# A change to a kernel

A Trainium2 kernel in Tile. Each change is traced through the code before it is run; then its result is given, and at the end why.

## The inputs

From the reference program:

~~~python
D_MODEL = 1024
BATCH = 1
SEQ = 1024
DEPTH = 1
CHUNK = 64
N_META = 16
Q_BLOCK = 128
N_PAD = Q_BLOCK - N_META
PREFIX = N_PAD + N_META
MIX_WIDTH = D_MODEL
RET_HEADS = 4
RET_DV = (MIX_WIDTH // 2) // RET_HEADS
RET_DK = RET_DV // 2
FOX_HEADS = 8
FOX_DH = (MIX_WIDTH // 2) // FOX_HEADS
D_FF = 2816
CONV_W = 3
ROPE_BASE = 10000.0
EPS = 1e-6
NEG = -1e30
RET_QK = RET_HEADS * RET_DK
RET_V = RET_HEADS * RET_DV
FOX_W = FOX_HEADS * FOX_DH
SPLIT_POINTS = (RET_QK, 2 * RET_QK, 2 * RET_QK + RET_V, 2 * RET_QK + 2 * RET_V,
                2 * RET_QK + 2 * RET_V + FOX_W, 2 * RET_QK + 2 * RET_V + 2 * FOX_W,
                2 * RET_QK + 2 * RET_V + 3 * FOX_W)
IN_WIDTH = 2 * RET_QK + 2 * RET_V + 3 * FOX_W + FOX_HEADS
kernel_name = "hymba_retention_fox_convffn_block"
_drawn_inputs = setup_inputs
def setup_inputs(seed: int = 0) -> dict:
    key = jax.random.key(seed)
    ks = jax.random.split(key, 13)
    f32 = jnp.float32
    return {
        "x": jax.random.normal(ks[0], (BATCH, SEQ, D_MODEL), f32),
        "meta_tokens": jax.random.normal(ks[1], (N_META, D_MODEL), f32),
        "attn_norm_g": 1.0 + 0.02 * jax.random.normal(ks[2], (DEPTH, D_MODEL), f32),
        "w_in": jax.random.normal(ks[3], (DEPTH, D_MODEL, IN_WIDTH), f32) * D_MODEL ** -0.5,
        "fox_forget_b": jax.random.uniform(ks[4], (DEPTH, FOX_HEADS), f32, 1.0, 5.0),
        "ret_norm_g": 1.0 + 0.02 * jax.random.normal(ks[5], (DEPTH, RET_V), f32),
        "w_out": jax.random.normal(ks[6], (DEPTH, MIX_WIDTH, D_MODEL), f32) * MIX_WIDTH ** -0.5,
        "ffn_norm_g": 1.0 + 0.02 * jax.random.normal(ks[7], (DEPTH, D_MODEL), f32),
        "w_up": jax.random.normal(ks[8], (DEPTH, D_MODEL, 2 * D_FF), f32) * D_MODEL ** -0.5,
        "conv_w": jax.random.normal(ks[9], (DEPTH, CONV_W, D_FF), f32) * CONV_W ** -0.5,
        "conv_b": 0.02 * jax.random.normal(ks[10], (DEPTH, D_FF), f32),
        "w_down": jax.random.normal(ks[11], (DEPTH, D_FF, D_MODEL), f32) * D_FF ** -0.5,
        "final_norm_g": 1.0 + 0.02 * jax.random.normal(ks[12], (D_MODEL,), f32),
    }
def setup_inputs(seed=0):
    import zlib
    import numpy as np
    out = dict(_drawn_inputs(seed))
    spreads = {}
    factors = {'attn_norm_g': 2.919,
     'ret_norm_g': 6.514,
     'ffn_norm_g': 4.136,
     'conv_b': 6.086,
     'final_norm_g': 2.891}
    for name, (base, spread) in spreads.items():
        noise = np.random.default_rng([zlib.crc32(name.encode()), seed]).standard_normal(out[name].shape)
        drawn = base * np.exp(spread * noise) if base else spread * noise
        out[name] = __import__('jax').numpy.asarray(drawn.astype(out[name].dtype))
    for name, factor in factors.items():
        out[name] = (out[name] * factor).astype(out[name].dtype)
    return out
~~~

## The kernel

This version passes the check below. Parts that the changes do not touch are left out, as marked.

~~~python
from contextlib import ExitStack, nullcontext
import numpy as np
import concourse.bass as bass
import concourse.tile as tile
from concourse import mybir
from concourse.bass import bass_isa
from concourse._compat import with_exitstack
F32 = mybir.dt.float32
F32R = mybir.dt.float32r
AF = mybir.ActivationFunctionType
ALU = mybir.AluOpType
PSUM = bass.MemoryType.PSUM
DRAM = bass.MemoryType.DRAM
P = 128
NM = 16
NF = 1024
NT = NM + NF
Q0 = 14
NQ = NT - Q0
KT = 8
NH_R = 4
NH_F = 8
NFT = 22
EPS = 1e-6
NEG = -1e30
CH_Q = [(0, 342), (342, 342), (684, 342)]
CX_T = [(0, 272), (272, 256), (528, 256), (784, 256)]
CX_Q = [(0, 258), (258, 256), (514, 256), (770, 256)]
TT = [(0, NM)] + [(NM + P * j, P) for j in range(8)]
KTILES = [(P * j, min(P, NT - P * j)) for j in range(9)]
S_AG, S_FG, S_LG, S_RG = 0, 8, 16, 24
S_CW, S_CB, S_FB, S_END = 28, 94, 116, 124
FX = {}
# ... lines 34 to 41 left out
RVW = [520, 512]
CHUNKS = [(14, 242), (256, 256), (512, 256), (768, 272)]
CW = 272
XG = [0, NM + 256, NM+512, NM+768, NT]
XT = [0, 3, 5, 7, 9]
RVE = "dve"
GL = [0, 0, 1, 1]
W1 = [1, 1, 1, 1, 1, 1, 1, 1]
XB = 4
RV = 3
LW = [[max(0, q + n - max(q, P * j)) for j in range(9) if P * j < q + n] for q, n in CHUNKS]
GRP = 2
NATIVE = (2, 3)
NA = 6
NB_ = 0
RB = 2
AHEAD = 1
ND = CHUNKS[3][0] - Q0
GP = 3
WARM = 9
WAB = 2
W0P = 3
NM_ = 2
SCALE = [[], [], [0, 1], [4, 5]]
SC6 = 1
SCP = 0
FIN = 1
FCH = [(0, 512), (512, 256), (768, 256)]
SUME = [255, 0, 0]
OUTE = [127, 8, 66]
@with_exitstack
def tile_hymba_block(ctx, tc, xt, xn, wrv0, wrv1, wft, wout, wup, wdn, small, cst, rope, dtab, out):
    nc = tc.nc
    act, dve, pool, pe, sp = nc.scalar, nc.vector, nc.gpsimd, nc.tensor, nc.sync
    def f(t):
        return t.bitcast(F32)
    def mk(es, name, bufs=1, **kw):
        return es.enter_context(tc.tile_pool(name=name, bufs=bufs, reuse_waits="tile", **kw))
    cp = mk(ctx, "const")
    dr = ctx.enter_context(tc.tile_pool(name="dram", bufs=1, space=DRAM))
# ... lines 82 to 86 left out
    mix_d = [dr.tile([P, NQ], F32, name=f"mix{k}") for k in range(KT)]
    def bank(pl):
        n = names[id(pl)]
        return pl.tile([P, 512], F32, tag=n, name=n)
    sm = cp.tile([P, S_END], F32, name="sm")
    idf = cp.tile([P, P], F32, name="idf")
    idr = cp.tile([P, P], F32R, name="idr")
    ones = cp.tile([P, 1], F32, name="ones")
    epsc = cp.tile([P, 1], F32, name="epsc")
    msk = cp.tile([P, P], F32R, name="msk")
    c_d = dr.tile([3, 9 * NH_F * P], F32, name="c_d")
    rts = [cp.tile([P, 9], F32, name=f"rts{i}") for i in range(len(XG) - 1)]
    r9 = cp.tile([P, 9], F32, name="r9")
    rT = cp.tile([9, P], F32, name="rT")
    def split(hi, lo, src, eng_lo):
        act.copy(hi, src)
        eng_lo.tensor_tensor(lo, src, f(hi), op=ALU.subtract)
    def rstd(d, n, src, scale, pl):
        pc, fc = (104, 10) if n == NT else (114, 9)
        ps = bank(pl)
        for c in range(fc):
            pe.matmul(ps[:pc, c:c + 1], lhsT=src[:, c::fc], rhs=ones, start=True, stop=True)
        r = cp.tile([P, 10], F32, tag="rst", name="rst", bufs=2)
        act.activation(r[:pc, :fc], ps[:pc, :fc], AF.Sqrt, bias=epsc[:pc], scale=scale)
        dve.reciprocal(r[:pc, :fc], r[:pc, :fc])
        sp.dma_start(d.rearrange("o (p c) -> (o p) c", c=fc), r[:pc, :fc])
# ... lines 113 to 115 left out
    def xbuf(ci, name):
        return xp.tile([P, KT * 272 if ci == 0 else 2 * NQ], F32R, tag="x0" if ci == 0 else "xc", name=name,
                       bufs=2 if ci == 0 else 6)
    xc = [[xbuf(ci, f"x{e}{ci}")[:, :KT * (b - a)].rearrange("p (k n) -> p k n", k=KT) for e in "hl"]
          for ci, (a, b) in enumerate(zip(XG, XG[1:]))]
    def X(e, k, a, n):
        ci = max(i for i in range(4) if XG[i] <= a)
        return xc[ci][e][:, k, a - XG[ci]:a - XG[ci] + n]
    wb = ExitStack()
    wf = mk(wb, "wf", 2)
    rb = wf.tile([P, NT], F32, name="rb", bufs=1)
    wge = ExitStack()
    wg = mk(wge, "wg", 2)
    def stage(nm, dt=F32):
        return sp_.tile([P, NT], dt, tag="st", name=nm)
    def load_ft(name, eng_lo, after=None):
        off = FX[name]
        hs, ls = [], []
        for half in range(2):
            raw = wf.tile([P, 512], F32, tag="raw", name="f_raw", bufs=RB)
            with tc.issue_after(after.ins) if after is not None else nullcontext():
                sp.dma_start(raw, wft[:, off + half * 512:off + (half + 1) * 512])
            h = wg.tile([P, 4, P], F32R, tag="fh", name="f_hi")
            l = wg.tile([P, 4, P], F32R, tag="fl", name="f_lo")
# ... lines 140 to 142 left out
        return hs, ls
    def proj_t(unit, chunks, t0):
        hs, ls = unit
        pss = []
        for a, n in chunks:
            pss.append(bank(pj)[:, :n])
            for k in range(KT):
                w_h, w_l = hs[k // 4][:, k % 4, :], ls[k // 4][:, k % 4, :]
                for i, (w_, e) in enumerate(((w_h, 0), (w_h, 1), (w_l, 0))):
                    pe.matmul(pss[-1], lhsT=w_, rhs=X(e, k, t0 + a, n),
                              start=(k == 0 and i == 0), stop=(k == KT - 1 and i == 2))
            yield pss[-1], (a, n)
    def proj_n(wt, k, ps, t0, c0, w):
        w_h, w_l = wt[k]
        x_h, x_l = X(0, k, t0, P), X(1, k, t0, P)
        pe.matmul(ps[:, :w], lhsT=x_h, rhs=w_h[:, c0:c0 + w], start=(k == 0), stop=False)
        pe.matmul(ps[:, :w], lhsT=x_h, rhs=w_l[:, c0:c0 + w], start=False, stop=False)
        pe.matmul(ps[:, :w], lhsT=x_l, rhs=w_h[:, c0:c0 + w], start=False, stop=(k == KT - 1))
    def load_rv(p, wr, pool_, k):
        w = RVW[p]
        raw = pool_.tile([P, 520], F32, tag="raw", name="rv_raw", bufs=RV)
        sp.dma_start(raw[:, :w], (wrv0, wrv1)[p][:, k * w:(k + 1) * w])
        h = wr.tile([P, 520], F32R, tag="rh", name="rv_hi", bufs=8)
        l = wr.tile([P, 520], F32R, tag="rl", name="rv_lo", bufs=8)
        split(h[:, :w], l[:, :w], raw[:, :w], (dve if RVE == "dve" or (RVE == "mix" and k % 2) else pool) if p == 0 else (dve, pool)[W1[k]])
        return h, l
    def forget_gates(bb, z):
        n = 9 * NH_F
        zf = z.rearrange("p a b -> p (a b)")
        t1, t2, t3, t4 = [bb.tile([P, n], F32, tag=f"fg{i}", name=f"fg{i}") for i in range(4)]
# ... lines 173 to 185 left out
        tri = bb.tile([P, 2 * P], F32, tag="tri", name="tri")
# ... lines 187 to 190 left out
        cs = bb.tile([P, n], F32, tag="fg3", name="cs")
        cp_ = bb.tile([P, n], F32, tag="fg1", name="cp")
# ... lines 193 to 199 left out
        ct = bb.tile([P, 2 * P], F32, tag="tri", name="ct")
        for i in range(3):
            c_ = bb.tile([P, n], F32R, tag="fg0", name="cpc")
# ... lines 203 to 209 left out
    def head_sum(h, rs_, sq, c_):
        pool.partition_all_reduce(rs_, sq, P, bass_isa.ReduceOp.add)
        sp.dma_start(ro_d[h][:, c_], rs_[0:1, :])
    def head_rstd(h):
        r = cp.tile([P, 10], F32, tag="rst", name="rst", bufs=2)
        ro2 = ro_d[h].rearrange("o (p c) -> (o p) c", c=9)
        sp.dma_start(r[:114, :9], ro2)
        act.activation(r[:114, :9], r[:114, :9], AF.Sqrt, bias=epsc[:114], scale=1.0 / P)
        dve.reciprocal(r[:114, :9], r[:114, :9])
        sp.dma_start(ro2, r[:114, :9])
    def retention(p, wt, ps_first):
        rw = RVW[p] - 256
        ots = [gp.tile([P, NQ], F32, tag="g", name="ot") for _ in range(2)]
        dts = []
        for s in range(2):
            dt = bk.tile([P, 514], F32, tag="dt", name="dt", bufs=2)
            sp.dma_start(dt, dtab[2 * p + s])
            dts.append(dt)
        rss = [bb.tile([P, P], F32, tag="rs", name="rs", bufs=2) for _ in range(2)]
        r2s = [None, None]
        if p == 0:
            z = bk.tile([P, 9, NH_F], F32, tag="z", name="z")
            pool.memset(z, 200.0)
        ev = [0]
        for b in range(4):
# ... lines 235 to 241 left out
            for j in js:
                t0, r = TT[j]
                tb = bk.tile([P, 384], F32, tag="ropet", name="ropet", bufs=3)
                sp.dma_start(tb[:r], rope[p, :r, j * 384:(j + 1) * 384])
                if ps_first is not None and b == 0:
                    ps = ps_first[0][j]
                else:
# ... lines 249 to 251 left out
                y = bk.tile([P, 4, 2, 32], F32, tag="ry", name="ry", bufs=2)
# ... lines 253 to 258 left out
                t1 = bk.tile([P, 4, 2, 32], F32, tag="rt1", name="rt1", bufs=2)
                t2 = bk.tile([P, 4, 2, 32], F32, tag="rt2", name="rt2", bufs=2)
# ... lines 261 to 265 left out
                nq = bk.tile([P, 384], F32R, tag="nq", name="nq", bufs=4)
                nk = bk.tile([P, 4, 64], F32R, tag="nk", name="nk", bufs=5)
# ... lines 268 to 275 left out
            for nm in ("ka", "qa", "ql", "kb", "qb"):
                if nm != "ql":
                    ops[nm] = bk.tile([P, CW], F32R, tag=nm, name=nm, bufs=2)
                def src(j, r):
                    nkf = nks[j].rearrange("p a b -> p (a b)")
                    return {"ka": nkf[:r, 0:P], "kb": nkf[:r, P:256], "qa": nqs[j][:r, 0:P],
                            "qb": nqs[j][:r, P:256], "ql": nqs[j][:r, 256:384]}[nm]
# ... lines 283 to 294 left out
            for j in js:
                t0, r = TT[j]
                if ps_first is not None and b == 0:
                    ps = ps_first[1][j]
                else:
# ... lines 300 to 302 left out
                vn = bk.tile([P, 2, 2, P], F32R, tag="vn", name="vn", bufs=5)
# ... lines 304 to 309 left out
            for s in range(2):
# ... lines 311 to 315 left out
                for (j, q_) in keys:
# ... lines 317 to 322 left out
                    sf = bb.tile([P, 258], F32, tag="sf", name="sf", bufs=2)
                    sh = bb.tile([P, 258], F32R, tag="sh", name="sh", bufs=3)
                    sl = bb.tile([P, 258], F32R, tag="sl", name="sl", bufs=3)
# ... lines 326 to 346 left out
                if b < 3:
# ... lines 348 to 353 left out
                    R = rss[s]
                    tmp = bb.tile([P, P], F32, tag="rtmp", name="rtmp", bufs=1)
# ... lines 356 to 363 left out
                    r2 = bb.tile([P, P], F32R, tag=f"r2{s}", name="r2", bufs=2)
# ... lines 365 to 369 left out
        def fin():
            for s in range(2):
                h = 2 * p + s
                sq = bb.tile([P, NQ], F32, tag="rsq", name="rsq") if p == 0 else stage("rsq")[:, :NQ]
# ... lines 374 to 377 left out
                else:
                    for hf in range(2):
                        c_ = slice(hf * NQ // 2, (hf + 1) * NQ // 2)
                        rs_ = bb.tile([P, NQ // 2], F32, tag="rss", name="rss")
# ... lines 382 to 391 left out
    qz = [[bk.tile([P, CW], F32R, name=f"qz{i}{s}") for s in range(2)] for i in range(2)]
# ... lines 393 to 395 left out
    warm = cp.tile([P, 1], F32, name="warm")
# ... lines 397 to 399 left out
    XW = max(b - a for a, b in zip(XG, XG[1:]))
    lx = []
    wt0 = []
    zt = xsp.tile([P, 640], F32R, name="zt")
# ... lines 404 to 413 left out
    def load_x(k, gi):
        c0, c1 = XG[gi], XG[gi + 1]
        n = c1 - c0
        xs = xsp.tile([P, XW], F32, tag="xs", name="xs", bufs=XB)[:, :n]
        lx.append(sp.dma_start(xs, xt[:, k * NT + c0:k * NT + c1]))
        if gi == 0:
            wt0.append(load_rv(0, wr, xsp, k))
        g = sm[:, S_AG + k:S_AG + k + 1]
        act.activation(xc[gi][0][:, k, :], xs, AF.Copy, scale=g)
        dve.scalar_tensor_tensor(xc[gi][1][:, k, :], xs, g, f(xc[gi][0])[:, k, :], op0=ALU.mult, op1=ALU.subtract)
    def rt_cols(gi):
        tiles = TT[XT[gi]:XT[gi + 1]]
        n = len(tiles)
        r_ = rts[gi][:, XT[gi]:XT[gi] + n]
        for i, (t0, r) in enumerate(tiles):
            xr = xsp.tile([P, 1024], F32, tag="xr", name="xr", bufs=2)
            lx.append(sp.dma_start(xr[:r], xn[t0:t0 + r, :]))
            act.activation(xr[:r], xr[:r], AF.Square, accum_out=r_[:r, i:i + 1])
        act.activation(r_, r_, AF.Sqrt, bias=epsc, scale=1.0 / 1024)
        dve.reciprocal(r_, r_)
# ... lines 434 to 452 left out
    ro_d = [dr.tile([1, NQ], F32, name=f"ro{h}") for h in range(4)]
    def norms():
        for i, r in enumerate(rts):
            dve.tensor_copy(r9[:, XT[i]:XT[i + 1]], r[:, XT[i]:XT[i + 1]])
        rb_d = dr.tile([1, NT], F32, name="rb_d")
        ps = bank(pv)
        pe.transpose(ps[:9, :P], r9, idf)
        act.copy(rT, ps[:9, :P])
        sp.dma_start(rb_d[:, 0:NM], rT[0:1, 0:NM])
        sp.dma_start(rb_d[:, NM:].rearrange("o (j p) -> (o j) p", p=P), rT[1:9, :])
        sp.dma_start(rb, rb_d.to_broadcast([P, NT]))
# ... lines 464 to 466 left out
    mixg_d = [dr.tile([P, NQ], F32, name=f"mixg{h}") for h in range(7)]
    def gate(h, gt, o, late=False):
        for ps, (a, n) in proj_t(load_ft(f"rg{h}", (dve, pool)[GL[h]], lx[-1] if h == 0 else None), CX_Q, Q0):
            dve.tensor_tensor(gt[:, a:a + n], ps, rb[:, Q0 + a:Q0 + a + n], op=ALU.mult)
        act.activation(gt, gt, AF.Silu)
        if late:
            sp.dma_start(o, ro_d[h].to_broadcast([P, NQ]))
            dve.tensor_tensor(gt, gt, o, op=ALU.mult)
            sp.dma_start(o, mix_d[h])
        dve.scalar_tensor_tensor(gt, gt, sm[:, S_RG + h:S_RG + h + 1], o, op0=ALU.mult, op1=ALU.mult)
        sp.dma_start(mixg_d[h] if late else mix_d[h], gt)
    def scale_rows(k, buf):
        raw, rc = buf("sraw")[:, :NQ], buf("src")[:, :NQ]
        sp.dma_start(raw, mix_d[k])
        sp.dma_start(rc, ro_d[k].to_broadcast([P, NQ]))
        pool.tensor_tensor(raw, raw, rc, op=ALU.mult)
        sp.dma_start(mixg_d[k], raw)
    EARLY = 6
    units_w = ["fq0", "fk0", "fv0", "fq1", "fk1", "fv1", "rg2", "fq2", "fk2", "fv2", "rg3", "fq3", "fk3", "fv3"] + [f"wo{d}" for d in range(KT)]
    raws, wts, qst, kst = {}, {}, {}, {}
    def w_dma(u):
        if u < len(units_w):
            nm = units_w[u]
            src = wout[int(nm[2])] if nm[:2] == "wo" else wft[:, FX[nm]:FX[nm] + KT * P]
            raws[u] = []
            for hf in range(2):
                n = (NA - 4) * P if nm[:2] == "wo" and int(nm[2]) < EARLY and hf else 512
                raw = wf.tile([P, 512], F32, tag="raw", name="f_raw", bufs=RB)
                sp.dma_start(raw[:, :n], src[:, hf * 512:hf * 512 + n])
                raws[u].append((raw, n // P))
# ... lines 497 to 517 left out
    HS = (slice(0, 64), slice(64, P))
    m7 = []
    k1, kB, q1, qB, qm = [[fp.tile([P, NT], F32R, name=f"{n}{s}") for s in range(2)]
# ... lines 521 to 528 left out
    vaH = [(fq, fp)[i].tile([P, 9, 3, 64], F32R, name=f"vaH{i}") for i in range(2)]
    vaL = [(fq, fp)[i].tile([P, 9, 3, 64], F32R, name=f"vaL{i}") for i in range(2)]
# ... lines 531 to 533 left out
    mxs = [fp.tile([P, 9, 3], F32, name=f"mx{i}") for i in range(2)]
    for t in mxs:
        pool.memset(t, NEG)
    rs_d = [dr.tile([1, NQ], F32, name=f"rs{i}") for i in range(2)]
    md = [dr.tile([2, 9 * P], F32, name=f"md{i}") for i in range(2)]
    def w_split(u):
        if u < len(units_w):
            wts[u] = []
            for raw, n in raws.pop(u):
                h = wg.tile([P, 4, P], F32R, tag="fh", name="f_hi")
                l = wg.tile([P, 4, P], F32R, tag="fl", name="f_lo")
                split(h[:, :n], l[:, :n], raw.rearrange("p (a b) -> p a b", b=P)[:, :n], dve)
                wts[u].append((h, l))
    def v_tiles(vst, p, g0, g1):
        T = bank(pT)
        for j in range(g0, g1):
            r = KTILES[j][1]
            pe.transpose(T[:r, (j - g0) * P:(j - g0 + 1) * P], vst[:, P * j:P * j + r], idf)
        for a, b, r in ((g0, min(g1, 8), P), (8, g1, NT - 8 * P)):
            if a < b:
                src = T[:r, (a - g0) * P:(b - g0) * P].rearrange("p (j s e) -> p j s e", s=2, e=64)
                hi, lo = vaH[p % 2][:r, a:b, 0::2, :], vaL[p % 2][:r, a:b, 0::2, :]
                act.copy(hi, src)
                dve.tensor_tensor(lo, src, f(hi), op=ALU.subtract)
    def gate_tail(h, gt):
        o = stage("aux")[:, :NQ]
        act.activation(gt, gt, AF.Silu)
        sp.dma_start(o, ro_d[h].to_broadcast([P, NQ]))
        def step1():
            dve.tensor_tensor(gt, gt, o, op=ALU.mult)
            sp.dma_start(o, mix_d[h])
        def step2():
            dve.scalar_tensor_tensor(gt, gt, sm[:, S_RG + h:S_RG + h + 1], o, op0=ALU.mult, op1=ALU.mult)
            sp.dma_start(mixg_d[h], gt)
        return [lambda: None, step1, lambda: None, step2]
    VT = ((0, 2), (2, 4), (4, 6), (6, 9))
    mt = {}
    def dense():
        late, c = [], 0
        def add(*x):
            nonlocal c
            if not late:
                c = 0
            late.extend(x)
        def tick():
            nonlocal c
            c += 1
            if late and c >= late[0][0]:
                late.pop(0)[1]()
                c = 0
        for u, nm in enumerate(units_w):
# ... lines 585 to 590 left out
            if kind in ("fq", "fk"):
                st = fq.tile([P, NT], F32, tag=kind, name=kind)
# ... lines 593 to 629 left out
    def prep_k(h):
        p, s = divmod(h, 2)
        h_, o_ = HS[s], HS[1 - s]
        prep_c(h)
        act.copy(kB[s][h_], kst[p][h_])
        dve.tensor_tensor(k1[s][o_], kst[p][h_], f(kB[s])[h_], op=ALU.subtract)
        dup[0] = sp.dma_start(f(k1[s])[h_], f(kB[s])[h_])
    def prep_c(h):
        s = h % 2
        o = 64 - 64 * s
        cd = c_d.rearrange("i (j h p) -> i j h p", h=NH_F, p=P)
        sp.dma_start(f(kB[s])[o:o + 3, 0:NM], cd[:, 0, h, 0:NM])
        sp.dma_start(f(kB[s])[o:o + 3, NM:].rearrange("i (j p) -> i j p", p=P), cd[:, 1:9, h, :])
    def prep_q(h):
        p, s = divmod(h, 2)
        h_, o_ = HS[s], HS[1 - s]
        c = slice(Q0, NT)
        act.copy(q1[s][h_, c], qst[p][h_, c])
        sp.dma_start(f(qm[s])[h_, c], f(q1[s])[h_, c])
        dve.tensor_tensor(qB[s][h_, c], qst[p][h_, c], f(q1[s])[h_, c], op=ALU.subtract)
        dup[0] = sp.dma_start(f(q1[s])[o_, c], f(q1[s])[h_, c])
    def max_step(h, j):
# ... lines 652 to 655 left out
        for ci, a in enumerate(range(0, w, 512)):
            n = min(512, w - a)
            last = a + n == w
            ps = bank(pS)
            pe.matmul(ps[:R - q_, :n], lhsT=qm[s][:, t0 + q_:t0 + R], rhs=kB[s][:, a:a + n], start=True, stop=not last)
            if last:
                pe.matmul(ps[:R - q_, n - R:n], lhsT=msk[:, q_:R], rhs=idr[:, :R], start=False, stop=True)
            dve.tensor_reduce(mxs[s][:R - q_, j, ci:ci + 1], ps[:R - q_, :n], axis=mybir.AxisListType.X, op=ALU.max)
    def max_end(h):
        s = h % 2
        mf = fp.tile([P, 9], F32, tag="mf", name="mf", bufs=2)
        dve.tensor_reduce(mf, mxs[s], axis=mybir.AxisListType.X, op=ALU.max)
        m2 = fp.tile([P, 2, 9], F32R, tag="m2", name="m2", bufs=2)
        dve.tensor_scalar(m2[:, 0, :], mf, -1.0, None, op0=ALU.mult)
        dve.scalar_tensor_tensor(m2[:, 1, :], mf, -1.0, f(m2)[:, 0, :], op0=ALU.mult, op1=ALU.subtract)
        return m2
    def max_rows(h, m2):
        s = h % 2
        T = bank(pT)
        pe.transpose(T[:18, :P], f(m2).rearrange("p a b -> p (a b)"), idf)
        mr = fp.tile([18, P], F32, tag="mr", name="mr", bufs=1)
        act.copy(mr, T[:18, :P])
        sp.dma_start(md[s].rearrange("i (j p) -> (i j) p", p=P), mr)
        o = 64 - 64 * s + 3
        sp.dma_start(f(qB[s])[o:o + 2, Q0:P], md[s][:, 0:P - Q0])
        dup[0] = sp.dma_start(f(qB[s])[o:o + 2, P:NT], md[s][:, P:NT])
# ... lines 682 to 698 left out
    NU = len(units) // NH_F
    pt, po_ = {}, {}
    def part_s(t):
# ... lines 702 to 704 left out
        pf = fp.tile([P, 512], F32, tag="pf", name="pf", bufs=3)
        P2 = fp.tile([P, 2, 512], F32R, tag="P2", name="P2", bufs=4)
        spans = []
        for (i, q0, n, off) in parts:
            t0, r = KTILES[i]
            diag = q0 < t0 + r
            for e, (k_, q_) in enumerate(((k1, q1), (kB, qB))):
                pe.matmul(ps[:r, off:off + n], lhsT=k_[s][:, t0:t0 + r], rhs=q_[s][:, q0:q0 + n],
                          start=(e == 0), stop=(e == 1 and not diag))
            if diag:
                m = t0 + r - q0
# ... lines 716 to 720 left out
        for r, a, b in spans:
            act.activation(pf[:r, a:b], ps[:r, a:b], AF.Exp)
        for r, a, b in spans:
            act.copy(P2[:r, 0, a:b], pf[:r, a:b])
        pt[t] = (P2, pf, spans)
    def part_d(t):
        P2, pf, spans = pt[t]
        for r, a, b in spans:
            dve.tensor_tensor(P2[:r, 1, a:b], pf[:r, a:b], f(P2)[:r, 0, a:b], op=ALU.subtract)
    o_t = {}
    def part_v(t):
# ... lines 732 to 735 left out
        last_u = t + 1 == len(units) or units[t + 1][:2] != (h, ci)
        if (h, ci) not in po_:
            po_[h, ci] = bank(pO)
        po = po_[h, ci]
        for x, (i, q0, n, off) in enumerate(parts):
# ... lines 741 to 744 left out
            for e, (v_, P_) in enumerate(((vH, 0), (vH, 1), (vL, 0))):
                pe.matmul(po[:, q0 - qs:qn], lhsT=v_, rhs=P2[:r, P_, off:off + n],
                          start=(i == 0 and e == 0), stop=(fin and e == 2))
        if not last_u:
            return
        h_, o_ = HS[s], HS[1 - s]
        if h not in o_t:
            o_t[h] = fp.tile([P, NQ], F32, tag="o", name="o", bufs=2)
# ... lines 753 to 761 left out
        if ci == 3:
            row = 64 - 64 * s
            sp.dma_start(rs_d[s], o[row:row + 1, :])
            sr = fp.tile([P, 9], F32, tag="sr", name="sr", bufs=2)
            sp.dma_start(sr[:114], rs_d[s].rearrange("o (p c) -> (o p) c", c=9))
            o_t[h] = (o, sr)
    def norm1(h):
        s = h % 2
        o, sr = o_t[h]
        dve.reciprocal(sr[:114], sr[:114])
        sp.dma_start(rs_d[s].rearrange("o (p c) -> (o p) c", c=9), sr[:114])
        rc = stage("rc")[:, :NQ] if wA[0] is None else wA[0].tile([P, NQ], F32, tag="rc", name="rc", bufs=1)
        sp.dma_start(rc[HS[s]], rs_d[s].to_broadcast([64, NQ]))
        o_t[h] = (o, rc)
    def norm2(h):
        p, s = divmod(h, 2)
        h_ = HS[s]
        o, rc = o_t.pop(h)
        dve.tensor_tensor(o[h_], o[h_], rc[h_], op=ALU.mult)
        if p < 3:
            sp.dma_start(mixg_d[4 + p][h_, :], o[h_])
        else:
            act.copy(m7[0][h_], o[h_])
            dve.tensor_tensor(m7[1][h_], o[h_], f(m7[0])[h_], op=ALU.subtract)
    def load_m(k, m):
        raw = f(m)[:, 1, :]
        with tc.issue_after(dup[0].ins):
            sp.dma_start(raw, mixg_d[k])
    def split_m(k):
        m = mt[k]
        split(m[:, 0, :], m[:, 1, :], f(m)[:, 1, :], dve)
    hres = [dr.tile([P, NQ], F32, name=f"hres{d}") for d in range(EARLY)]
    hst = {}
    def h_load(d):
        if d < EARLY:
            hst[d] = stage("hst")[:, :NQ] if wA[0] is None or d == EARLY - 1 else wA[0].tile([P, NQ], F32, tag="hst", name="hst", bufs=2)
            sp.dma_start(hst[d], xt[:, d * NT + Q0:(d + 1) * NT])
    def fill(u0):
        pss = {}
        def part(d, ci, ks, first, stop):
            if first:
                pss[ci] = bank(pj)
            ps, (a, n) = pss[ci], CH_Q[ci]
            for k in ks:
                w_h, w_l = (t[:, k % 4, :] for t in wts[u0 + d][k // 4])
                for i, (w_, hl) in enumerate(((w_h, 0), (w_h, 1), (w_l, 0))):
                    pe.matmul(ps[:, :n], lhsT=w_, rhs=mt[k][:, hl, a:a + n],
                              start=(first and k == ks[0] and i == 0), stop=(stop and k == ks[-1] and i == 2))
                    yield 160
            if stop:
                dve.tensor_tensor(hst[d][:, a:a + n], ps[:, :n], hst[d][:, a:a + n], op=ALU.add)
# ... lines 813 to 835 left out
    ENG = {mybir.EngineType.PE, mybir.EngineType.DVE, mybir.EngineType.Activation, mybir.EngineType.Pool}
    LAG = 3
# ... lines 838 to 840 left out
    def run(upto):
        while done[0] < upto:
            c = next(dn, 0)
            if c == 0:
                done[0] = 1 << 60
            done[0] += c
    U = KT * 9 * 160
    V = U
    F = EARLY * 9 * NA * 160
    END = 11 * U + 3 * U + F + 2400
    g0 = 3 * U + U // 2
    GOAL = [g0 + (END - g0) * h // 8 for h in range(8)] + [1 << 50]
# ... lines 853 to 856 left out
    SPLIT = (4, 4, 5, 5, 6, 7, 8, 8, 9)
    with tc.manual_schedule(engines=ENG):
        for s_ in range(2):
            rs_ = fp.tile([P, NQ], F32, tag="o", name="rss", bufs=2)
# ... lines 861 to 875 left out
        scale_rows(1, lambda n: fp.tile([P, NQ], F32, tag="o", name=n, bufs=2))
# ... lines 877 to 879 left out
        for t in range(len(units) + LAG):
# ... lines 881 to 891 left out
            if h == 6 and at == 12:
                load_m(6, mt[6])
                w6r = mk(wb, "w6r")
                for d in range(4):
                    wo_raw[d] = w6r.tile([P, (KT - NA) * P], F32, name=f"wo_raw{d}")
# ... lines 897 to 929 left out
    PAIR = ((0, 514, 258, 2), (514, 512, 256, 0))
    ORD = (6, 7, 0, 1, 2, 3, 4, 5)
    SEQ = (("A11", "B11"), ("S2", "T2"), ("A12", "B21"), ("S3", "T3"), ("S1", "T1"), ("A22", "T4"), ("S4", "B22"))
    CK = (KT - NA) * P
    KH = NFT // 2
# ... lines 935 to 939 left out
    Hp = [(h0, h1)[p].tile([P, KT, PAIR[p][1]], F32, name=f"Hp{p}") for p in range(2)]
    hsave = [dr.tile([P, NQ], F32, name=f"hs{d}") for d in range(KT)]
    ops = [{}, {}]
    def b_tile(p, nm):
        if p == 0:
            ops[p][nm] = b0.tile([P, 2, 4, 258 if nm in ("B11", "B21") else 256], F32R, name=f"B0{nm}")
        else:
            n = 256
            t = xp.tile([P, KT * 272], F32R, tag="x0", name=f"B1{nm}", bufs=2) if nm == "B11" else \
                xp.tile([P, 2 * NQ], F32R, tag="xc", name=f"B1{nm}", bufs=6)
            ops[p][nm] = t[:, :8 * n].rearrange("p (h k n) -> p h k n", h=2, k=4)
        return ops[p][nm]
    w6 = [wo.tile([P, 2, CK], F32R, name=f"wo6{d}") for d in range(EARLY)]
    def load_w(d):
        raw = wf.tile([P, 512], F32, tag="raw", name="wo_raw", bufs=RB)
        for x in range(2):
            wo_raw[d + x] = raw[:, CK * x:CK * (x + 1)]
            sp.dma_start(wo_raw[d + x], wout[d + x][:, NA * P:])
    def split_w(d):
        split(w6[d][:, 0], w6[d][:, 1], wo_raw.pop(d), pool if d < 2 else dve)
    CH = {0: (0, 0, 258), 1: (0, 258, 256), 2: (1, 0, 512)}
# ... lines 961 to 977 left out
    def rest_h(c, d, ps):
        p, a, n = CH[c]
        c0 = PAIR[p][0] + a
        hsl = Hp[p][:, d, a:a + n]
        dve.tensor_tensor(hsl, ps[:, :n], hsl, op=ALU.add)
        sp.dma_start(hsave[d][:, c0:c0 + n], hsl)
# ... lines 984 to 1004 left out
    def rest_acc(c, sq, eng):
        if sq is not None:
            eng.tensor_tensor(accs[c], sq, accs[c], op=ALU.add)
    on = h1.tile([P, P], F32, name="on")
    def norm(c):
# ... lines 1010 to 1012 left out
        r = h1.tile([P, 4], F32, tag="fr", name="fr", bufs=2)[:, :m]
# ... lines 1014 to 1026 left out
        for j in range(m):
            dgs.append(h1.tile([P, P], F32, tag="dg", name="dg", bufs=4))
# ... lines 1029 to 1035 left out
    prs, bsum, tts = {}, {}, [{}, {}]
    def hn(c, *ds):
        p, a, w = CH[c]
        for d in ds:
            h = Hp[p][:, d, a:a + w]
            dve.scalar_tensor_tensor(h, h, sm[:, S_FG + d:S_FG + d + 1], prs[c][:, :w], op0=ALU.mult, op1=ALU.mult)
    def b_src(p, nm):
        if nm[0] == "T":
            return bsum[p, nm]
        i, j = int(nm[1]) - 1, int(nm[2]) - 1
        c, w = (PAIR[p][1] - 256, 256) if j else (0, PAIR[p][2])
        return Hp[p][:, 4 * i:4 * i + 4, c:c + w]
    def b_hi(p, nm):
        t = ops[p][nm] if nm in ops[p] else b_tile(p, nm)
        act.copy(t[:, 0], b_src(p, nm))
    def b_lo(p, nm, eng):
        t = ops[p][nm]
        eng.tensor_tensor(t[:, 1], b_src(p, nm), f(t[:, 0]), op=ALU.subtract)
    def b_sub(p, nm):
        x, y = {"T1": ("B12", "B11"), "T2": ("B22", "T1"), "T3": ("B22", "B12"), "T4": ("B21", "T2")}[nm]
        c, off = PAIR[p][1] - 256, PAIR[p][3]
        half = {"B11": (0, off), "B12": (0, c), "B21": (1, off), "B22": (1, c)}
        v = [bsum[p, s_] if s_[0] == "T" else Hp[p][:, 4 * half[s_][0]:4 * half[s_][0] + 4, half[s_][1]:half[s_][1] + 256]
             for s_ in (x, y)]
        x = nm in ("T3", "T4") if p == 0 else False
        if x not in tts[p]:
            tts[p][x] = xp.tile([P, 2 * NQ], F32, tag="xc", name="tt", bufs=6) if p == 0 else sd_buf
        o = tts[p][x][:, (0 if nm in ("T1", "T3") else 1024):][:, :1024].rearrange("p (k n) -> p k n", k=4)
        bsum[p, nm] = o
        dve.tensor_tensor(o, *v, op=ALU.subtract)
    raws = {}
    def raw_load(ft, pl):
        raws[ft] = [pl.tile([P, 2, 512], F32, tag="uraw", name="u_raw", bufs=2) for _ in range(2)]
        for hf in range(2):
            sp.dma_start(raws[ft][hf].rearrange("p a b -> p (a b)"), wup[ft, :, hf * 1024:(hf + 1) * 1024])
    srcs, units_u, first = {}, {}, {}
    def sums(ft, nm, eng=None):
        r0, r1 = raws[ft]
        A = {"A11": r0[:, 0], "A21": r0[:, 1], "A12": r1[:, 0], "A22": r1[:, 1]}
        s_ = srcs.setdefault(ft, dict(A))
        t = Wr.tile([P, 512], F32, tag=nm, name=nm)
        x, y, o = {"S1": ("A21", "A22", ALU.add), "S2": ("S1", "A11", ALU.subtract),
                   "S3": ("A11", "A21", ALU.subtract), "S4": ("A12", "S2", ALU.subtract)}[nm]
        (eng or pool).tensor_tensor(t, s_[x], s_[y], op=o)
        s_[nm] = t
    def split_u(t, src, eng):
        act.copy(t[:, 0], src)
        eng.tensor_tensor(t[:, 1], src, f(t[:, 0]), op=ALU.subtract)
    def unit_hi(ft, i):
        nm = SEQ[i][0]
        if (ft, i) in first:
            t = first[ft, i]
        else:
            t = Wu.tile([P, 2, 512], F32R, tag="unit", name="unit", bufs=6)
        units_u[ft, i] = t
        act.copy(t[:, 0], srcs[ft][nm])
    def unit_lo(ft, i):
        t = units_u[ft, i]
        dve.tensor_tensor(t[:, 1], srcs[ft][SEQ[i][0]], f(t[:, 0]), op=ALU.subtract)
    def unit(ft, i):
        unit_hi(ft, i)
        unit_lo(ft, i)
    BK = {}
    def prod(ft, i, p):
        nm = SEQ[i][1]
        n = 258 if p == 0 and i in (0, 2) else 256
        key = (ft, p, "ababcbc"[i])
        new = i in (0, 1, 4)
        if new:
            BK[key] = bank({"a": pa, "b": pb, "c": pc}[key[2]])
        ps = BK[key]
        w, o = units_u[ft, i], ops[p][nm]
        for k in range(4):
            for j, (wi, hl) in enumerate(((0, 0), (0, 1), (1, 0))):
                pe.matmul(ps[:, :n], lhsT=w[:, wi, k * P:(k + 1) * P], rhs=o[:, hl, k, :],
                          start=(new and k == 0 and j == 0), stop=(k == 3 and j == 2), skip_group_check=not new)
    s1t, ats, bts = {}, {}, {}
    def post(ft, i, p):
        c0, _, n, off = PAIR[p]
        B_ = lambda x: BK[ft, p, x][:, off if x == "a" else 0:][:, :256]
        fr = 512 * p
        if i == 0:
            s1t[p] = Wu.tile([P, 256], F32, tag=f"s1{p}", name="s1")
            act.copy(s1t[p], B_("a"))
        elif i == 1:
            if p == 0:
                ats[ft] = Wu.tile([P, NQ], F32, tag="at", name="at")
            at = ats[ft]
            dve.tensor_tensor(at[:, c0 + n:c0 + n + 256], B_("b"), s1t[p], op=ALU.add)
        elif i == 2:
            act.copy(ats[ft][:, c0:c0 + n], BK[ft, p, "a"][:, :n])
        elif i == 3:
            if p == 0:
                bts[ft] = stage("bt")[:, :NF]
            dve.tensor_tensor(bts[ft][:, fr + 256:fr + 512], B_("b"), s1t[p], op=ALU.add)
        elif i == 4:
            x = bts[ft][:, fr + 256:fr + 512]
            dve.tensor_tensor(x, B_("c"), x, op=ALU.add)
        elif i == 5:
            dve.tensor_tensor(bts[ft][:, fr:fr + 256], B_("b"), s1t[p], op=ALU.add)
        else:
            x = ats[ft][:, c0 + n:c0 + n + 256]
            dve.tensor_tensor(x, B_("c"), x, op=ALU.add)
    cas, us = {}, {}
    def conv1(ft):
        at = ats[ft]
        cw = [sm[:, S_CW + 22 * i + ft:S_CW + 22 * i + ft + 1] for i in range(3)]
        ca = cas[ft] = stage("ca")[:, :NF]
        act.activation(ca, at[:, 0:NF], AF.Copy, scale=cw[0])
        dve.scalar_tensor_tensor(ca, at[:, 1:1 + NF], cw[1], ca, op0=ALU.mult, op1=ALU.add)
        dve.scalar_tensor_tensor(ca, at[:, 2:2 + NF], cw[2], ca, op0=ALU.mult, op1=ALU.add)
    u_d = {nm: dr.tile([KH, P, 512], F32, name=f"u{nm}") for nm in ("B11", "B12", "B21", "B22", "T1", "T2", "T3", "T4")}
    s_d = {nm: dr.tile([KH, P, 512], F32, name=f"w{nm}") for nm in ("S1", "S2", "S3", "S4")}
    old = {}
    def t_load(kt):
        old[kt] = po_s.tile([P, 2, 512], F32, tag="old", name="old")
        sp.dma_start(old[kt][:, 0], u_d["T1"][kt])
        sp.dma_start(old[kt][:, 1], u_d["B12"][kt])
    def conv2(ft):
        ca = cas.pop(ft)
        act.activation(ca, ca, AF.Silu, bias=sm[:, S_CB + ft:S_CB + ft + 1])
        u = us[ft] = po_s.tile([P, 2, 512], F32, tag="u", name="u", bufs=2)
        dve.tensor_tensor(u.rearrange("p a b -> p (a b)"), bts.pop(ft), ca, op=ALU.mult)
        hi = ft // KH
        kt = ft % KH
        for t_ in range(2):
            sp.dma_start(u_d[f"B{1 + hi}{1 + t_}"][kt], u[:, t_])
    def tsum(ft):
        u = us.pop(ft)
        kt = ft % KH
        def one(nm, x, y):
            tg = "T2" if nm == "T1" else nm
            t = po_s.tile([P, 512], F32, tag=f"{tg}o", name=f"{nm}o")
            dve.tensor_tensor(t, x, y, op=ALU.subtract)
            sp.dma_start(u_d[nm][kt], t)
            return t
        if ft < KH:
            one("T1", u[:, 1], u[:, 0])
        else:
            o = old.pop(kt)
            t2 = one("T2", u[:, 1], o[:, 0])
            yield
            one("T3", u[:, 1], o[:, 1])
            yield
            one("T4", u[:, 0], t2)
    sdt = {}
    def sd_load(ft):
        kt, hf = divmod(ft, 2)
        sdt[0] = sd_buf[:, 0:1024].rearrange("p (a b) -> p a b", a=4)
        sdt[1] = sd_buf[:, 1024:2048].rearrange("p (a b) -> p a b", a=4)
        for i in range(2):
            for dh in range(2):
                sp.dma_start(sdt[0][:, 2 * i + dh], wdn[kt + KH * i][:, 512 * dh + 256 * hf:512 * dh + 256 * hf + 256])
    def sd_sum(ft):
        kt, hf = divmod(ft, 2)
        A11, A21, A12, A22 = (sdt[0][:, i] for i in range(4))
        S1, S2, S3, S4 = (sdt[1][:, i] for i in range(4))
        pool.tensor_tensor(S1, A21, A22, op=ALU.add)
        pool.tensor_tensor(S2, S1, A11, op=ALU.subtract)
        pool.tensor_tensor(S3, A11, A21, op=ALU.subtract)
        pool.tensor_tensor(S4, A12, S2, op=ALU.subtract)
        for nm, t in zip(("S1", "S2", "S3", "S4"), (S1, S2, S3, S4)):
            sp.dma_start(s_d[nm][kt][:, 256 * hf:256 * hf + 256], t)
    DSEQ = (("A11", "B11"), ("S2", "T2"), ("A12", "B21"), ("S3", "T3"), ("S1", "T1"), ("A22", "T4"), ("S4", "B22"))
    d_raw, d_units, d_next, d_two, d_last = {}, {}, [0], [None], [None]
    dp = [None, None]
    def d_src(nm, kt):
        if nm[0] == "A":
            return wdn[kt + KH * (int(nm[2]) - 1)][:, 512 * (int(nm[1]) - 1):512 * int(nm[1])]
        return (s_d if nm[0] == "S" else u_d)[nm][kt]
    def d_load(g):
        if g < 7 * KH and g not in d_raw:
            i, kt = divmod(g, KH)
            if g < 2:
                d_raw[g] = Wr.tile([P, 2, 512], F32, tag="uraw", name="d_raw", bufs=2)
            elif g < 6:
                if g % 2 == 0:
                    d_two[0] = xp.tile([P, KT * 272], F32, tag="x0", name="d_raw", bufs=2) if g == 2 else \
                        xp.tile([P, 2 * NQ], F32, tag="xc", name="d_raw", bufs=6)
                d_raw[g] = d_two[0][:, 1024 * (g % 2):1024 * (g % 2 + 1)].rearrange("p (a b) -> p a b", a=2)
            else:
                d_raw[g] = dp[0].tile([P, 2, 512], F32, tag="draw", name="d_raw", bufs=6)
            for x in range(2):
                d_last[0] = sp.dma_start(d_raw[g][:, x], d_src(DSEQ[i][x], kt))
    def d_unit():
        g, x = divmod(d_next[0], 2)
        if g >= 7 * KH:
            return
        d_next[0] += 1
        if x == 0:
            d_load(g)
        pl, nb = (Wu, 6) if g < 6 else (dp[1], 12)
        t = pl.tile([P, 2, 512], F32R, tag="unit", name="d_u", bufs=nb)
        split_u(t, d_raw[g][:, x], dve)
        d_units[g, x] = t
        if x == 1:
            d_raw.pop(g)
            if dp[0] is not None:
                d_load(g + 6)
    X = Y = None
    def d_mm(g, j, c, n, new):
        i, kt = divmod(g, KH)
        a_, b_ = d_units[g, 0], d_units[g, 1]
        ps = (X, Y)[i in (1, 3, 5)][j]
        for m, (wi, hl) in enumerate(((0, 0), (0, 1), (1, 0))):
            pe.matmul(ps[:, c:c + n], lhsT=a_[:, wi, j * P:(j + 1) * P], rhs=b_[:, hl, c:c + n],
                      start=(new and m == 0), stop=(kt == KH - 1 and m == 2), skip_group_check=i in (2, 3, 5, 6))
    wz = ExitStack()
    LA = 3
    with tc.manual_schedule(engines=ENG):
# ... lines 1246 to 1249 left out
        def h_loads(p):
            c0, cw, _, _ = PAIR[p]
            for d in ORD:
                sp.dma_start(Hp[p][:, d, :], hres[d][:, c0:c0 + cw] if d < EARLY else
                             xt[:, d * NT + Q0 + c0:d * NT + Q0 + c0 + cw])
        def wo_w(d):
            return (w6[d][:, 0], w6[d][:, 1]) if d < EARLY else wts[units_w.index(f"wo{d}")]
        def mm(c, di):
            *_, r = rest_mm(c, di, ORD[di], wo_w(ORD[di]))
            return r
# ... lines 1260 to 1280 left out
        *_, r = g
        hn(0, 0, 1, 2)
        rest_h(1, 7, r)
        sq = rest_sq(1, 7)
        hn(0, 3)
        for di, d in enumerate(ORD[2:], 2):
            r = mm(1, di)
            if di == 2:
                b_hi(0, "B11")
                b_lo(0, "B11", pool)
            rest_h(1, d, r)
            rest_acc(1, sq, dve)
            sq = rest_sq(1, d)
        hn(0, 4)
        rest_acc(1, sq, dve)
        hn(0, 5, 6)
        g = rest_mm(2, 0, 6, wo_w(6))
        for _ in range(3):
            next(g)
        nrm[1] = norm(1)
        next(nrm[1])
        for _ in range(3):
            next(g)
        prs[1] = next(nrm[1])
        *_, r = g
        hn(0, 7)
        b_hi(0, "B21")
        b_lo(0, "B21", pool)
        hn(1, 4, 5, 6, 7)
        b_hi(0, "B22")
        hn(1, 0, 1, 2, 3)
        b_lo(0, "B22", pool)
        rest_h(2, 6, r)
        sq2 = [rest_sq(2, 6)]
        r = mm(2, 1)
        b_sub(0, "T1")
        b_sub(0, "T2")
        b_hi(0, "T2")
        b_sub(0, "T3")
        rest_h(2, 7, r)
        sq2.append(rest_sq(2, 7))
        wb.close()
        Wr = mk(wz, "Wr")
        raw_load(0, Wr)
        nrm = norm(2)
        next(nrm)
        def units0():
            fu = xp.tile([P, 2 * NQ], F32R, tag="xc", name="fu", bufs=6)[:, :2048].rearrange("p (i h n) -> p i h n", i=2, h=2)
            first.update({(0, i): fu[:, i] for i in range(2)})
            unit(0, 0)
            unit(0, 1)
        todo = [[lambda: b_lo(0, "T2", dve)],
                [lambda: b_hi(0, "T3"), lambda: b_sub(0, "T4")],
                [lambda: b_lo(0, "T3", dve), lambda: b_hi(0, "T1"), lambda: b_hi(0, "T4")],
                [lambda: sums(0, "S1", dve), lambda: sums(0, "S2", dve), units0],
                [],
                []]
        for di, d in enumerate(ORD[2:], 2):
            r = mm(2, di)
            rest_h(2, d, r)
            sq2.append(rest_sq(2, d))
            if di > 2:
                nrm.send(sq2.pop(0))
            for t_ in todo.pop(0):
                t_()
        hz.close()
        hw.close()
        Wu = mk(wz, "Wu")
        Wx = mk(wz, "Wx")
        raw_load(1, Wx)
        sd_buf = xp.tile([P, KT * 272], F32, tag="x0", name="sd", bufs=2)
        b_lo(0, "T1", dve)
        sums(0, "S3", dve)
        unit(0, 2)
        unit(0, 3)
        b_lo(0, "T4", dve)
        prod(0, 0, 0)
        post(0, 0, 0)
        nrm.send(sq2.pop(0))
        prod(0, 1, 0)
        nrm.send(sq2.pop(0))
        post(0, 1, 0)
        nrm.send(sq2.pop(0))
        unit(0, 4)
        unit(0, 5)
        for x in ((0, "S4"), (1, "S1"), (1, "S2")):
            sums(*x)
        unit_hi(0, 6)
        unit_hi(1, 0)
        prod(0, 2, 0)
        prs[2] = next(nrm)
        post(0, 2, 0)
        prod(0, 3, 0)
        hn(2, 0, 1, 2, 3)
        post(0, 3, 0)
        b_hi(1, "B11")
        b_lo(1, "B11", pool)
        unit_lo(0, 6)
        prod(0, 4, 0)
        hn(2, 4, 5)
        post(0, 4, 0)
        prod(0, 5, 0)
        hn(2, 6, 7)
        post(0, 5, 0)
        prod(0, 6, 0)
        unit_lo(1, 0)
        post(0, 6, 0)
        prod(1, 0, 0)
        b_sub(1, "T1")
        post(1, 0, 0)
        b_hi(1, "T1")
        b_sub(1, "T2")
        first[1, 1] = Wr.tile([P, 2, 512], F32R, tag="uraw", name="unit", bufs=2)
        unit_hi(1, 1)
        b_hi(1, "T2")
        b_lo(1, "T1", dve)
        prod(0, 0, 1)
        post(0, 0, 1)
        unit_lo(1, 1)
        b_hi(1, "B21")
        b_lo(1, "T2", dve)
        prod(0, 4, 1)
        prod(1, 1, 0)
        first[1, 2] = Wr.tile([P, 2, 512], F32R, tag="uraw", name="unit", bufs=2)
        unit_hi(1, 2)
        b_lo(1, "B21", dve)
        prod(0, 1, 1)
        b_sub(1, "T3")
        post(0, 1, 1)
        b_hi(1, "T3")
        prod(0, 2, 1)
        post(0, 2, 1)
        unit_lo(1, 2)
        prod(1, 2, 0)
        b_tile(1, "B22")
        b_hi(1, "B22")
        b_lo(1, "T3", dve)
        b_sub(1, "T4")
        b_hi(1, "T4")
        prod(0, 3, 1)
        b_lo(1, "B22", dve)
        post(0, 3, 1)
        post(0, 4, 1)
        sums(1, "S3")
        b_lo(1, "T4", dve)
        prod(0, 6, 1)
        post(0, 6, 1)
        prod(0, 5, 1)
        ho.close()
        po_ = mk(bo, "po", side="right")
        lastp = [(5, 1)]
        unit(1, 3)
        po_s = po_
        sd_load(0)
        for ft in range(1, NFT):
            pl = (Wr, Wx)
            for i in range(7):
                for p in range(2):
                    if (ft, i, p) not in ((1, 0, 0), (1, 1, 0), (1, 2, 0)):
                        prod(ft, i, p)
                pf, pi = (ft, i - 1) if i else (ft - 1, 6)
                if (pf, pi) == (0, 6):
                    post(0, *lastp.pop())
                else:
                    for p in range(2):
                        if (pf, pi, p) != (1, 0, 0):
                            post(pf, pi, p)
                g = 7 * ft + i + LA
                if (ft, i) == (1, 0):
                    pass
                elif g < 7 * NFT:
                    unit(*divmod(g, 7))
                else:
                    d_unit()
                if i == 0:
                    conv1(ft - 1)
                    if ft + 1 < NFT:
                        raw_load(ft + 1, pl[(ft + 1) % 2])
                    if ft >= KH:
                        t_load(ft - KH)
                if i == 1:
                    conv2(ft - 1)
                    sums(ft, "S4")
                if i == 2:
                    ts = tsum(ft - 1)
                if 2 <= i < 5:
                    next(ts, None)
                if i == 5:
                    sd_sum(ft - 1)
                    sd_load(ft)
                if ft + 1 == NFT and 1 <= i < 6:
                    d_load(i)
                if ft + 1 < NFT:
                    if i in (3, 4, 6):
                        sums(ft + 1, {3: "S1", 4: "S2", 6: "S3"}[i])
        d_unit()
        post(NFT - 1, 6, 0)
        post(NFT - 1, 6, 1)
        conv1(NFT - 1)
        conv2(NFT - 1)
        for _ in tsum(NFT - 1):
            pass
        sd_sum(NFT - 1)
        bo.close()
        do = ExitStack()
        dp[0] = mk(do, "dr", side="right")
        dp[1] = mk(do, "du", side="right")
        for g in range(6, 8):
            d_load(g)
        H2 = [xp.tile([P, 2 * NQ], F32, tag="xc", name=f"H{i}", bufs=6)[:, :2 * NF].rearrange("p (a n) -> p a n", a=2)
              for i in range(4)]
        H = [H2[d % 4][:, d // 4] for d in range(KT)]
        H0, H1 = slice(0, 512), slice(512, NF)
        X = [bank(pl) for pl in (pa, pa, pc, pc)]
        Y = [bank(pl) for pl in (pb, pb, px, px)]
        s1d = {}
        def d_post(i, j):
            ps = (X, Y)[i in (1, 3, 5)][j]
            if i == 0:
                if j % 2 == 0:
                    s1d[j] = stage("s1d")[:, :NF] if j else Wu.tile([P, NQ], F32, tag="at", name="s1d")
                    s1d[j], s1d[j + 1] = s1d[j][:, 0:512], s1d[j][:, 512:1024]
                act.copy(s1d[j], ps)
                for d, c in ((j, H1), (4 + j, H0), (4 + j, H1)):
                    pool.tensor_tensor(H[d][:, c], H[d][:, c], s1d[j], op=ALU.add)
                return
            for d, c in {1: [(j, H1)], 2: [(j, H0)], 3: [(4 + j, H1)], 4: [(4 + j, H1)], 5: [(4 + j, H0)]}[i]:
                dve.tensor_tensor(H[d][:, c], ps, H[d][:, c], op=ALU.add)
        es = None
        acs = {}
        def sq_add(ci, d):
            c0, n = FCH[ci]
            hsl = H[d][:, c0:c0 + n]
            if ci not in acs:
                acs[ci] = es.tile([P, n], F32, name=f"ac{ci}")
                act.activation(acs[ci], hsl, AF.Square)
            else:
                sq = es.tile([P, 512], F32, tag="sq4", name="sq4", bufs=4)[:, :n]
                act.activation(sq, hsl, AF.Square)
                (pool if ci == 0 else dve).tensor_tensor(acs[ci], acs[ci], sq, op=ALU.add)
        prd = {}
        def f_norm(ci):
            c0, n = FCH[ci]
            m = n // P
            ps = (pb, px)[ci % 2].tile([P, 512], F32, tag=("psb", "psx")[ci % 2], name="nps")
            for j in range(m):
                pe.matmul(ps[:, j:j + 1], lhsT=acs[ci][:, j * P:(j + 1) * P], rhs=ones, start=True, stop=True)
            r = es.tile([P, 4], F32, tag="fr", name="fr", bufs=3)[:, :m]
            act.activation(r, ps[:, :m], AF.Sqrt, bias=epsc, scale=1.0 / 1024)
            dve.reciprocal(r, r)
            pr = (pb, px)[ci % 2].tile([P, 512], F32, tag=("psb", "psx")[ci % 2], name="pr")[:, :n]
            for j in range(m):
                dg = es.tile([P, P], F32, tag="dg", name="dg", bufs=4)
# ... lines 1534 to 1536 left out
            if OUTE[ci]:
                prd[ci][1] = es.tile([P, n], F32, name=f"prs{ci}")
                act.copy(prd[ci][1], pr)
        fo = {}
        def f_emit(ci, d):
# ... lines 1542 to 1544 left out
            if d % m == 0:
                fo[ci] = es.tile([P, m, n], F32, tag="fo", name="fo", bufs=8)
# ... lines 1547 to 1556 left out
        NL = 3
        for g in range(7 * KH):
# ... lines 1559 to 1568 left out
            if i == 1 and kt == 4:
                wz.close()
                es = mk(do, "es")
                on = es.tile([P, P], F32, name="on2")
# ... lines 1573 to 1640 left out
def _pack(inputs):
# ... lines 1642 to 1644 left out
    W = a["w_in"][0]
# ... lines 1646 to 1662 left out
def kernel(**inputs):
    import concourse.bacc as _bacc
    from concourse.bass_utils import run_bass_kernel_spmd as _run
    nc = _bacc.Bacc("TRN2", target_bir_lowering=False, num_devices=1)
    arrays = _pack(inputs)
    args = [nc.dram_tensor(n, v.shape, mybir.dt.from_np(v.dtype), kind="ExternalInput").ap() for n, v in arrays.items()]
    o = nc.dram_tensor("out_0_dram", (NF, NF), F32, kind="ExternalOutput").ap()
    with tile.TileContext(nc, schedule_with_timeline_sim=True) as tc:
        tile_hymba_block(tc, *args, o)
    r = _run(nc, [arrays], core_ids=[0])
    got = r.results[0]["out_0_dram"]
    return np.ascontiguousarray(got.T).reshape(1, NF, NF)
~~~

## The check

Each version is built for the chip and then run in the instruction-level simulator with its race detector on. The run must end, and the outputs must be finite and agree with the reference within bounds. A version can fail by a data race, a semaphore race, a deadlock, NaN or inf, wrong values, a read of memory that it has not written, or a refusal by the build. The simulator fills memory that was never written with NaN and refuses most reads of bytes that still belong to an earlier tile. Tile gives a tile its slot at its first write; tiles of one tag take their slots in the order in which the code first writes them, while other ready work may be reordered; a deadlock over slots is found when the kernel is built.

## Change 1, to the kernel above

~~~diff
--- before.py
+++ after.py
@@ -1359,10 +1359,12 @@
         nrm.send(sq2.pop(0))
         prod(0, 1, 0)
         nrm.send(sq2.pop(0))
+        unit_hi(0, 4)
+        unit_hi(0, 5)
         post(0, 1, 0)
+        unit_lo(0, 4)
         nrm.send(sq2.pop(0))
-        unit(0, 4)
-        unit(0, 5)
+        unit_lo(0, 5)
         for x in ((0, "S4"), (1, "S1"), (1, "S2")):
             sums(*x)
         unit_hi(0, 6)
@@ -1371,8 +1373,9 @@
         prs[2] = next(nrm)
         post(0, 2, 0)
         prod(0, 3, 0)
-        hn(2, 0, 1, 2, 3)
+        hn(2, 0, 1)
         post(0, 3, 0)
+        hn(2, 2, 3)
         b_hi(1, "B11")
         b_lo(1, "B11", pool)
         unit_lo(0, 6)
@@ -1414,18 +1417,19 @@
         prod(1, 2, 0)
         b_tile(1, "B22")
         b_hi(1, "B22")
+        b_lo(1, "B22", dve)
+        post(0, 4, 1)
+        prod(0, 6, 1)
         b_lo(1, "T3", dve)
+        post(0, 6, 1)
         b_sub(1, "T4")
         b_hi(1, "T4")
         prod(0, 3, 1)
-        b_lo(1, "B22", dve)
-        post(0, 3, 1)
-        post(0, 4, 1)
         sums(1, "S3")
         b_lo(1, "T4", dve)
-        prod(0, 6, 1)
-        post(0, 6, 1)
+        post(0, 3, 1)
         prod(0, 5, 1)
+        conv1(0)
         ho.close()
         po_ = mk(bo, "po", side="right")
         lastp = [(5, 1)]
@@ -1453,7 +1457,8 @@
                 else:
                     d_unit()
                 if i == 0:
-                    conv1(ft - 1)
+                    if ft > 1:
+                        conv1(ft - 1)
                     if ft + 1 < NFT:
                         raw_load(ft + 1, pl[(ft + 1) % 2])
                     if ft >= KH:
~~~

### Trace

1. The diff, hunk by hunk.
 - Hunk 1: `unit(0, 4)` and `unit(0, 5)` are split into `unit_hi`/`unit_lo` and moved before and around `post(0, 1, 0)` and one `nrm.send`. It touches `Wu` tag `unit` (6 slots), `srcs[0]` and bank b of pair 0.
 - Hunk 2: `hn(2, 0, 1, 2, 3)` is split around `post(0, 3, 0)`. It touches `Hp[1]`, `prs[2]` and `bts[0]`.
 - Hunk 3: `b_lo(1, "B22", dve)`, `post(0, 4, 1)`, `prod(0, 6, 1)` and `post(0, 6, 1)` move earlier. `post(0, 3, 1)` moves later, behind `b_lo(1, "T4", dve)`. It touches `ops[1]`, banks b/c of pair 1, `ats[0]` and `bts[0]`.
 - Hunks 3 and 4: `conv1(0)` is called before `ho.close()`, and the loop calls `conv1(ft - 1)` only for `ft > 1`. It touches `cas[0]` and the stage tag `st`.

2. Hunk 1, sources. `unit_hi(0, 4)` copies `srcs[0][SEQ[4][0]]`, which is S1, written by `sums(0, "S1", dve)` in the `todo` list. `unit_hi(0, 5)` copies A22, which is `r1[:, 1]` of `raws[0]`, loaded by `raw_load(0, Wr)`. `srcs[0]` was set up by the first `sums`. Both sources exist before the new position.

3. Hunk 1, slots. Does the unit tag change order? First writes in `Wu` run (0,2), (0,3), (0,4), (0,5), (0,6), (1,0): six tiles for `bufs=6`, in the same order as before. Units (0,0) and (0,1) live in `fu`, so they take none. Each new copy on the scalar engine therefore finds a free slot. `unit_lo` for each follows its `unit_hi`, and `prod(0, 4, 0)` and `prod(0, 5, 0)` come well after. This part closes.

4. Hunk 1, neighbours. `post(0, 1, 0)` is a vector add of bank b and `s1t[0]` into `ats[0]`. The scalar copies now in front of it touch neither operand. The inside of `norm` is partly left out, but its sends keep their number and order: the three remain three.

5. Hunk 2. `hn(2, d...)` scales `Hp[1][:, d, 0:512]`. The first reader is `b_hi(1, "B11")`, through `Hp[1][:, 0:4, 0:256]`, and it needs d = 0 to 3. The new order is `hn(2, 0, 1)`, `post(0, 3, 0)`, `hn(2, 2, 3)`, `b_hi(1, "B11")`, so all four rows are scaled first. `post(0, 3, 0)` reads bank b and `s1t[0]`, which `hn` does not write. No reader is overtaken.

6. What `bts[0]` holds at that point. `post(0, 3, 0)` runs `bts[ft] = stage("bt")[:, :NF]` and writes, with `fr = 0`, columns 256 to 511. `post(0, 4, 0)` updates columns 256 to 511. `post(0, 5, 0)` writes columns 0 to 255. Columns 512 to 1023 belong to pair 1 (`fr = 512 * p`) and have no writer so far.

7. Hunk 3, operand pieces. `b_lo(1, "B22", dve)` follows `b_hi(1, "B22")` directly and reads `t[:, 0]` just written. `prod(0, 6, 1)` multiplies S4 by B22 with both halves present, because the new `b_lo` comes before it. `b_lo` T3, then `b_sub` and `b_hi` T4 still precede `prod(0, 3, 1)` and `prod(0, 5, 1)` as needed: `prod(0, 3, 1)` uses T3 (`DSEQ` is not involved; `SEQ[3]` is S3/T3), and `prod(0, 5, 1)` uses T4, whose low half is written before it.

8. Hunk 3, PSUM banks of pair 1. The string `"ababcbc"` gives 4 to c, 6 to c, 3 to b and 5 to b. Bank c is opened by `prod(0, 4, 1)`, read by `post(0, 4, 1)`, extended by `prod(0, 6, 1)` and read by `post(0, 6, 1)`. That order is kept. Does bank b also keep its order? `prod(0, 1, 1)`, `post(0, 1, 1)`, `prod(0, 3, 1)`, `post(0, 3, 1)`, `prod(0, 5, 1)`: yes, the read of the partial sum sits before the next product. No bank is consumed too early or too late.

9. Hunk 3, SBUF destination of `post(0, 4, 1)`. The code is `x = bts[ft][:, fr + 256:fr + 512]` and `dve.tensor_tensor(x, B_("c"), x, op=ALU.add)`. With p = 1, `fr = 512`, so x is columns 768 to 1023, read as an input. Who wrote them? The only initialising writer is `post(0, 3, 1)`: `dve.tensor_tensor(bts[ft][:, fr + 256:fr + 512], B_("b"), s1t[p], op=ALU.add)`. In the old order `post(0, 3, 1)` stood immediately before `post(0, 4, 1)`. In the new order it stands after `b_lo(1, "T4", dve)`, later than `post(0, 4, 1)`.

10. Could another write fill columns 768 to 1023 of this tile first? Step 6 lists the three earlier writes, and they end at column 511. `post(0, 5, 1)` writes 512 to 767 and only runs at `ft == 1`. No memset of the stage tile appears between its allocation and this point. `bts[0]` is a new tile of tag `st`, so these bytes are either leftovers of an earlier stage tile or were never written. Manual scheduling keeps the vector engine in code order, and even the dependency tracker sees the later `post(0, 3, 1)` as an overwrite, not a producer.

11. The value afterwards. `post(0, 3, 1)` then stores bank b plus `s1t[1]` over the same columns, which drops the bank c term. Even if the stale read were tolerated, columns 768 to 1023 of ft = 0 would lack S1·T1, and the product feeding `conv2(0)` would be wrong.

12. `post(0, 6, 1)` updates `ats[0][:, 770:1026]`, initialised by `post(0, 1, 1)`, which precedes it. This one closes, unlike the `bts` case.

13. `conv1(0)` early. It reads `ats[0]` columns 0 to 1025. Writers: 0 to 257 `post(0, 2, 0)`; 258 to 513 `post(0, 1, 0)` and `post(0, 6, 0)`; 514 to 769 `post(0, 2, 1)`; 770 to 1025 `post(0, 1, 1)` and `post(0, 6, 1)`. All come before it. `cas[0]` is consumed by `conv2(0)` at `ft == 1`, `i == 1`. The stage order, bt then ca, is unchanged; the depth of that pool is left out.

14. Weighing. Met first, and on every schedule, is the read in `post(0, 4, 1)` of `bts[0]` columns 768 to 1023 before any write under that tile. The wrong sum of step 11 would come later. The forecast is a refusal of a read of bytes never written for this tile or still holding an earlier tile's data.

Verdict before the run: it reads memory that it has not written, or goes out of bounds (chance of passing: 3 in 100).

### Result

The version read memory that it had not written, or went out of bounds.

~~~text
RuntimeError: Attempt to read data for sbuf tensor bt_8257 (id: 962) accessed memory that's potentially conflicting with
  - sq3_8070 (line 130, id: 936)
~~~

## Trying a fix

Step 9 found this fault. `bt_8257` is `bts[0]`, whose columns 768 to 1023 `post(0, 4, 1)` reads unwritten; `sq3_8070`, with line 130 and id 936, is the earlier tile there. Swapping the seeding and adding roles for this pair keeps the new order and mends step 11.

~~~diff
--- before.py
+++ after.py
@@ -1128,8 +1128,9 @@
             if p == 0:
                 bts[ft] = stage("bt")[:, :NF]
-            dve.tensor_tensor(bts[ft][:, fr + 256:fr + 512], B_("b"), s1t[p], op=ALU.add)
+            x = bts[ft][:, fr + 256:fr + 512]
+            dve.tensor_tensor(x, B_("b"), x if (ft, p) == (0, 1) else s1t[p], op=ALU.add)
         elif i == 4:
             x = bts[ft][:, fr + 256:fr + 512]
-            dve.tensor_tensor(x, B_("c"), x, op=ALU.add)
+            dve.tensor_tensor(x, B_("c"), s1t[p] if (ft, p) == (0, 1) else x, op=ALU.add)
         elif i == 5:
             dve.tensor_tensor(bts[ft][:, fr:fr + 256], B_("b"), s1t[p], op=ALU.add)
~~~

`post(0, 4, 1)` now writes bank c plus `s1t[1]`, and `post(0, 3, 1)` adds bank b, so the three terms remain and only their rounding order changes. `s1t[1]` was written by `post(0, 0, 1)` and stays live until `post(0, 5, 1)`. Each add has one PSUM input. The remaining risk is the early `conv1(0)`: its stage slot depends on a pool depth that is not printed, though the tag's order is unchanged. A pass is likely. Chance of passing: 91 in 100.

The patched version passed the check.

The pass confirms that `bts[0]` columns 768 to 1023 now have a base value, and that the three terms agree within bounds. It cures the fault: `post(0, 4, 1)` stores and `post(0, 3, 1)` adds. No moved line is undone and no ordering is added; only the rounding order differs. The early `conv1(0)` passed with the rest, though no hunk was tested alone. The patched version was not run on a chip.

## Why change 1 failed

The code decides the case: in `post`, branch `i == 3` stores and branch `i == 4` accumulates, so the storing call has to come first. The refusal comes from the checker's rule on bytes that still belong to an earlier tile. Before the change, `post(0, 3, 1)` stood directly before `post(0, 4, 1)`, which protected the read.

A chip would be harmed too (not run): nothing in the code stops the read there, and the later store would lose S1·T1.

The trace in hindsight. Step 9 decided it and holds, with step 6 supplying that pair 0's writes end at column 511 and step 10 that `post(0, 5, 1)` runs only in the loop. The result settles step 10's alternative: the bytes belonged to an earlier tile.

Step 11's second fault, the dropped bank c term, follows from the code and was not reached by the failing run. The patched version does not have it, since `post(0, 3, 1)` now adds to what `post(0, 4, 1)` stored. Step 4 rested on `norm`, partly left out, and step 13 left the stage pool's depth open; the patched version passed with both moves in place.

To carry over. When evacuation calls of a multi-step accumulation into one SBUF tile are reordered, list for each column range which call stores and which read-modify-writes, and check that a store still comes first and that no later store overwrites the sum.
